# A change to a kernel

A Trainium2 kernel in raw Bass. Each change is traced through the code before it is run; then its result is given, and at the end why.

## The inputs

From the reference program:

~~~python
D_MODEL = 1024
BATCH = 1
SEQ = 512
DEPTH = 1
CHUNK = 64
N_META = 16
CONV_WIDTH = D_MODEL // 2
CONV_K = 3
SB_HEADS = 8
SB_HEAD_DIM = 64
SB_WIDTH = SB_HEADS * SB_HEAD_DIM
Q_BLOCK = 128
PEER_HEADS = 8
PEER_N_KEYS = 128
PEER_N_EXPERTS = PEER_N_KEYS * PEER_N_KEYS
PEER_TOPK = 16
PEER_KEY_DIM = 256
PEER_HALF = PEER_KEY_DIM // 2
PEER_TOKEN_BLOCK = 128
IN_WIDTH = 3 * CONV_WIDTH + 3 * SB_WIDTH + 2 * D_MODEL
EPS = 1e-6
kernel_name = "hybrid_conv_stickbreak_peer_block"
_drawn_inputs = setup_inputs
def setup_inputs(seed: int = 0) -> dict:
    key = jax.random.key(seed)
    ks = jax.random.split(key, 14)
    d = D_MODEL
    f32 = jnp.float32
    return {
        "x": jax.random.normal(ks[0], (BATCH, SEQ, d), f32),
        "meta": jax.random.normal(ks[1], (N_META, d), f32),
        "norm1_g": 1.0 + 0.05 * jax.random.normal(ks[2], (d,), f32),
        "w_in": jax.random.normal(ks[3], (d, IN_WIDTH), f32) * d ** -0.5,
        "conv_w": jax.random.normal(ks[4], (CONV_K, CONV_WIDTH), f32) * CONV_K ** -0.5,
        "w_branch_a": jax.random.normal(ks[5], (CONV_WIDTH, d), f32) * CONV_WIDTH ** -0.5,
        "w_branch_b": jax.random.normal(ks[6], (SB_WIDTH, d), f32) * SB_WIDTH ** -0.5,
        "w_out": jax.random.normal(ks[7], (d, d), f32) * d ** -0.5,
        "norm2_g": 1.0 + 0.05 * jax.random.normal(ks[8], (d,), f32),
        "peer_w_q": jax.random.normal(ks[9], (d, PEER_HEADS * PEER_KEY_DIM), f32) * d ** -0.5,
        "peer_subkeys": jax.random.normal(ks[10], (PEER_HEADS, 2, PEER_N_KEYS, PEER_HALF), f32) * PEER_HALF ** -0.5,
        "peer_u": jax.random.normal(ks[11], (PEER_N_EXPERTS, d), f32) * d ** -0.5,
        "peer_v": jax.random.normal(ks[12], (PEER_N_EXPERTS, d), f32) * 0.5,
        "final_g": 1.0 + 0.05 * jax.random.normal(ks[13], (d,), f32),
    }
def setup_inputs(seed=0):
    import zlib
    import numpy as np
    out = dict(_drawn_inputs(seed))
    spreads = {}
    factors = {}
    for name, (base, spread) in spreads.items():
        noise = np.random.default_rng([zlib.crc32(name.encode()), seed]).standard_normal(out[name].shape)
        drawn = base * np.exp(spread * noise) if base else spread * noise
        out[name] = __import__('jax').numpy.asarray(drawn.astype(out[name].dtype))
    for name, factor in factors.items():
        out[name] = (out[name] * factor).astype(out[name].dtype)
    return out
~~~

## The kernel

This version passes the check below. Parts that the changes do not touch are left out, as marked.

~~~python
from contextlib import ExitStack, contextmanager
import concourse.bass as bass
from concourse import mybir
F32 = mybir.dt.float32
U32 = mybir.dt.uint32
ALU = mybir.AluOpType
ACT = mybir.ActivationFunctionType
AX_X = mybir.AxisListType.X
P = 128
D = 1024
DC = D // P
SEQ = 512
TILES = SEQ // P
META = 16
PAD = P - META
CONV = 512
CC = CONV // P
PAIRS = 4
HEADS = 8
TOPK = 16
SEL = HEADS * TOPK
EPS = 1e-6
NEG = -3.0e38
GELU_A = 0.044715
GELU_B = 1.5957691216057308
UNIT_C, UNIT_G, UNIT_Q = 12, 16, 8
WR = 4
TURN_C, TURN_G, TURN_Q = UNIT_C // WR, UNIT_G // WR, UNIT_Q // WR
GROUP = (TILES - 1) * P
SB_HEADS = 8
BATCH = 4
NBATCH = SEL // BATCH
RING = 2 * BATCH
WOVEN = 28
EARLY = NBATCH - WOVEN
BY_DVE = {b: 2 for b in range(EARLY, EARLY + 4 + 8)}
class Chain:
    def __init__(self, eng, sem):
        self.eng, self.sem, self.base, self.k = eng, sem, 0, 0
    def link(self, ins):
        self.k += 1
        ins.then_inc(self.sem, 1)
        self.eng.wait_ge(self.sem, self.base + self.k)
    @contextmanager
    def loop(self, count, per):
        first = self.base + self.k
        with self.eng.Fori(0, count) as i:
            self.base, self.k = first + i * per, 0
            yield i
            assert self.k == per, f"{self.k} links in the loop's body"
        self.base, self.k = first + count * per, 0
def hybrid_block(nc, xT, x, g1, cw, g2, gf, sk, weights, table, out):
    with ExitStack() as ctx:
        def sb(name, shape, dt=F32):
            return ctx.enter_context(nc.sbuf_tensor(name, shape, dt))
        def sem(name):
            return ctx.enter_context(nc.semaphore(name))
# ... lines 58 to 64 left out
        g1_sb = sb("g1_sb", [P, DC])
        cw_sb = sb("cw_sb", [P, CC, 3])
# ... lines 67 to 81 left out
        sg = sb("sg", [P, 4 * P])
        mixT = sb("mixT", [P, 2, P])
        x1 = sb("x1", [P, 2, D])
# ... lines 85 to 102 left out
        idx = sb("idx", [P, 2, SEL], U32)
        gate = sb("gate", [P, 2, SEL])
        rows = sb("rows", [P, RING, 2 * D])
        stage_idx = sb("stage_idx", [P, 2, BATCH], U32)
        act = sb("act", [P, 2, BATCH])
        g_arg = sb("g_arg", [P, 2, BATCH])
        g_exp = sb("g_exp", [P, 2, BATCH])
        coef = sb("coef", [P, 2, BATCH])
        diag = sb("diag", [P, RING, P])
        pf = ctx.enter_context(nc.psum_tensor("pf", [P, 4, 512], F32))
        px = ctx.enter_context(nc.psum_tensor("px", [P, D], F32))
        py = ctx.enter_context(nc.psum_tensor("py", [P, D], F32))
        s_const = sem("s_const")
        s_masks = sem("s_masks")
        s_fill = sem("s_fill")
        w_in = [sem(f"w_in{i}") for i in range(WR)]
        x_in = sem("x_in")
        res_in = sem("res_in")
        sq_ready = sem("sq_ready")
        ssum_mm = sem("ssum_mm")
        rstd_ready = sem("rstd_ready")
        h_ready = sem("h_ready")
        c_mm = sem("c_mm")
        c_ev = sem("c_ev")
        cs_used = sem("cs_used")
        conv_done = sem("conv_done")
# ... lines 129 to 136 left out
        o_ev = sem("o_ev")
        gate_mm = sem("gate_mm")
        ge_ready = sem("ge_ready")
        br_mm = sem("br_mm")
        mix_ready = sem("mix_ready")
        x1_mm = sem("x1_mm")
        rs2_ready = sem("rs2_ready")
        h2_ready = sem("h2_ready")
# ... lines 145 to 166 left out
        def width(g):
            return P + META if g == 0 else GROUP
        def tokens(g):
            return P if g == 0 else GROUP
        def lo(g):
            return PAD if g == 0 else 0
        def col(f):
            return 0 if f == 0 else P * (f - 1)
        def h_tile(f):
            return hT[:, :, P:2 * P] if f == 0 else hT[:, :, col(f):col(f) + P]
        def first_turn(f):
            return (TURN_C + TURN_G + TURN_Q) * f if f < 2 else 2 * TURN_C + (TURN_G + TURN_Q) * f
        def gate_turn(f):
            return first_turn(f) + (TURN_C if f < 2 else 0)
        def by_dve(n):
            return BY_DVE.get(n, 0) if isinstance(n, int) else 0
        def by_dve_before(n):
            return sum(k for b, k in BY_DVE.items() if not isinstance(n, int) or b < n)
        def two_banks(u):
            b = 2 * (u % 2) if u < 6 else 0
            return pf[:, b:b + 2, :]
        acc = h2[:, 1, :]
        h2T = cs[:].rearrange("p a b n -> p (a b n)")[:, 0:D].rearrange("p (c n) -> p c n", c=DC)
        def logit_banks(f, h):
            e = h % 2
            return pf[:, 2 + e, :] if f < 2 else pf[:, 2 * e:2 * e + 2, :].rearrange("p b n -> p (b n)")
        w_unit = [wring[:, s, :].rearrange("p (c n) -> p c n", c=DC) for s in range(WR)]
        w_out_unit = wring[:, 3, :].rearrange("p (c n) -> p c n", c=2)
        def weave(chain, f, batch, before, after, links):
            peer = f > 0
            first = EARLY if f == 1 else 0
            per = links["batch"] * peer
            def step(phase, b, u, *args):
                before.get(phase, nothing)(f, *args)
                if peer:
                    batch(f - 1, first + b, u)
                after.get(phase, nothing)(f, *args)
            if f < 2:
                if f == 0:
                    before.get("head", nothing)(0)
                    after.get("head", nothing)(0)
                for b, units in enumerate(((0,), (1,), (2, 3), (4, 5))):
                    step("proj", b, b % 2, units)
                at, batches, units = 4, SB_HEADS, 6
            else:
                step("plain", 0, 0)
                at, batches, units = 1, SB_HEADS + 2, 0
            for n in range(SB_HEADS + 2):
                more = (6 + n,) if n < units else ()
                stages = [(h,) if 0 <= h < SB_HEADS else () for h in (n, n - 1, n - 2)]
                for phase, part in (("values", stages[2]), ("logits", stages[0]), ("proj", more)):
                    before.get(phase, nothing)(f, part)
                if peer and n < batches:
                    batch(f - 1, first + at + n, (at + n) % 2)
                for phase, part in (("values", stages[2]), ("sums", stages[1]), ("logits", stages[0]),
                                    ("weights", stages[1]), ("proj", more)):
                    after.get(phase, nothing)(f, part)
            at += batches
            before.get("prime", nothing)(f)
            with chain.loop(4, links["gates"] + 2 * per) as i:
                step("gates", at + 2 * i, at % 2, i)
                step("out", at + 1 + 2 * i, (at + 1) % 2, i)
            if f < 2:
                before.get("norm", nothing)(f)
                after.get("norm", nothing)(f)
            else:
                step("norm", 19, 1)
            if peer:
                with chain.loop(2, 4 * (links["topk"] + per)) as i:
                    for s in range(4):
                        step("topk", 20 + 4 * i + s, s % 2, 4 * i + s, s, i)
            else:
                for s in range(4):
                    step("topk", 0, 0, s, s, 0)
                before.get("head", nothing)(1)
                after.get("head", nothing)(1)
                before.get("start", nothing)(0)
                for s in range(4):
                    before.get("topk", nothing)(0, 4 + s, s, 1)
                    batch(0, s, s % 2)
                    after.get("topk", nothing)(0, 4 + s, s, 1)
        def tail(chain, j, batch, links):
            first = {0: NBATCH, TILES - 1: 0}.get(j, WOVEN)
            if first < NBATCH:
                with chain.loop((NBATCH - first) // 2, 2 * links["batch"]) as i:
                    for u in range(2):
                        batch(j, first + 2 * i + u, u)
        def program(chain, batch, before, after, links):
            weave(chain, 0, batch, before, after, links)
            for j in range(TILES):
                if j > 0:
                    before.get("start", nothing)(j)
                if j < TILES - 1:
                    weave(chain, j + 1, batch, before, after, links)
                tail(chain, j, batch, links)
                after.get("tile", nothing)(j)
        def nothing(*_):
            pass
        block = ctx.enter_context(nc.Block())
        @block.sync
        def _(sp_q):
            sp_q.dma_start(hT[:, :, PAD:2 * P], xT[:, :, 0:P + META]).then_inc(x_in, 16)
            sp_q.dma_start(g1_sb[:], g1).then_inc(s_const, 16)
            sp_q.dma_start(cw_sb[:], cw).then_inc(s_const, 16)
            for s in range(WR):
                sp_q.dma_start(wring[:, s, :], weights[s]).then_inc(w_in[s], 16)
            sp_q.dma_start(g2_b[:], g2.partition_broadcast(P)).then_inc(s_const, 16)
            sp_q.dma_start(gf_b[:], gf.partition_broadcast(P)).then_inc(s_const, 16)
            sp_q.dma_start(sk_sb[:], sk).then_inc(s_const, 16)
            def turn(unit, free):
                for s, (done, count) in enumerate(free):
                    sp_q.wait_ge(done, count)
                    src = weights[unit + s] if isinstance(unit, int) else \
                        weights[bass.ds(unit + s, 1)].rearrange("o p n -> (o p) n")
                    sp_q.dma_start(wring[:, s, :], src).then_inc(w_in[s], 16)
            for f in range(TILES):
                heads = [(q_mm, HEADS * f - WR + s + 1) for s in range(WR)]
                if f < 2:
                    if f > 0:
                        turn(0, heads)
                    with sp_q.Fori(1, TURN_C) as t:
                        turn(WR * t, [(c_mm, UNIT_C * f - WR + s + 1 + t * WR) for s in range(WR)])
                    turn(UNIT_C, [(c_mm, UNIT_C * f + UNIT_C - WR + s + 1) for s in range(WR)])
                else:
                    turn(UNIT_C, heads)
                with sp_q.Fori(1, TURN_G + 1) as t:
                    n = t + 4 * f
                    turn(UNIT_C + WR * t, [(gate_mm, n), (gate_mm, n), (br_mm, n), (x1_mm, n)])
                turn(UNIT_C + UNIT_G + WR, [(q_mm, HEADS * f + s + 1) for s in range(WR)])
        @block.gpsimd
        def _(pool):
            pool.wait_ge(s_fill, 1)
            nc.gpsimd.affine_select(out=ident[:], in_=ones[:], compare_op=ALU.is_equal, fill=0.0, base=0,
                                    pattern=[[-1, P]], channel_multiplier=1)
            nc.gpsimd.affine_select(out=neg_tri[:], in_=neg_ones[:], compare_op=ALU.is_ge, fill=0.0, base=0,
                                    pattern=[[-1, P]], channel_multiplier=1)
            nc.gpsimd.affine_select(out=past[:], in_=ones[:], compare_op=ALU.is_gt, fill=0.0, base=0,
                                    pattern=[[1, P]], channel_multiplier=-1)
            nc.gpsimd.iota(iota16[:], pattern=[[1, TOPK]], base=0, channel_multiplier=0,
                           allow_small_or_imprecise_dtypes=True).then_inc(s_masks, 1)
            def gather(j, b, u):
                n = NBATCH * j + b
                for s in range(BATCH):
                    slot = BATCH * u + s
                    if not (isinstance(n, int) and n < 2):
                        pool.wait_ge(v_done, BATCH * n - RING + s + 1)
                        pool.nop(nofuse=True)
                    nc.gpsimd.tensor_copy(stage_idx[:, u, s:s + 1], idx[:, j % 2, bass.ds(BATCH * b + s, 1)]).then_inc(st_idx, 1)
                    pool.wait_ge(st_idx, BATCH * n + s + 1)
                    pool.nop(nofuse=True)
                    nc.gpsimd.indirect_dma_start(
                        out=rows[:, slot, :], out_offset=None, in_=table,
                        in_offset=bass.IndirectOffsetOnAxis(ap=stage_idx[:, u, s:s + 1], axis=0),
                    ).then_inc(row_in[slot], 16)
            per_head = TOPK // BATCH
            def head_rows(j, h):
                pool.wait_ge(idx_ready, HEADS * j + h + 1)
                for b in range(per_head):
                    gather(j, per_head * h + b, b % 2)
            for j in range(TILES):
                if j == 0:
                    head_rows(0, 0)
                with pool.Fori(1 if j == 0 else 0, HEADS) as h:
                    head_rows(j, h)
        @block.scalar
        def _(eng):
            chain = Chain(eng, act_self)
            link = chain.link
            def activation(*a, **k):
                return nc.scalar.activation(*a, **k)
            def copy(o, i):
                return activation(o, i, ACT.Copy)
            def rsqrt_mean(dst, tmp, src):
                link(activation(tmp, src, ACT.Ln, scale=1.0 / D, bias=eps[:]))
                return activation(dst, tmp, ACT.Exp, scale=-0.5)
            def square(g):
                n = width(g)
                if g == 0:
                    eng.wait_ge(s_fill, 2)
                eng.wait_ge(x_in, 16 * (g + 1))
                for r in range(4):
                    if r >= 2:
                        eng.wait_ge(ssum_mm, 4 * g + r - 1)
                    dst = (h2 if r % 2 else x1)[:, 1, 0:2 * n].rearrange("p (c n) -> p c n", c=2)
                    activation(dst, hT[:, 2 * r:2 * r + 2, lo(g):lo(g) + n], ACT.Square).then_inc(sq_ready, 1)
            def head_scale(g):
                n = width(g)
                eng.wait_ge(ssum_mm, 4 * (g + 1))
                rsqrt_mean(rstd[:, 0:n], rstd[:, 0:n], pf[:, 0, 0:n]).then_inc(rstd_ready, 1)
                load_residual(g)
            def load_residual(f):
                if f >= 2:
                    eng.wait_ge(out_stored, 16 * (f - 1))
                eng.dma_start(x1[:, f % 2, :], x[P * f:P * (f + 1), :]).then_inc(res_in, 16)
            def proj(g, units):
                for u in units:
                    proj_unit(g, u)
            def proj_unit(g, u):
                n, t = width(g), tokens(g)
                bank = two_banks(u)
                new = bank[:, :, 0:n]
                eng.wait_ge(c_mm, UNIT_C * g + u + 1)
                if u < 2:
                    at = PAD if g == 0 else 2 * P
# ... lines 371 to 381 left out
                else:
# ... lines 383 to 386 left out
                    ins = copy(cs[:, u % 2, :, 0:n], new)
                ins.then_inc(c_ev, 1)
            def attn(f, heads):
                nk = f + 2
                if f >= 2 and 0 in heads:
                    load_residual(f)
                for h in heads:
                    s = sp[:, h % 2, 0:nk * P]
                    eng.wait_ge(z_mm, SB_HEADS * f + h + 1)
                    link(activation(s, logit_banks(f, h)[:, 0:nk * P], ACT.Abs))
                    link(activation(s, s, ACT.Exp, scale=-1.0))
                    activation(s, s, ACT.Ln, bias=1.0).then_inc(ln_ready, 1)
            def weights_of(f, heads):
                nk = f + 2
                for h in heads:
                    e = h % 2
                    last = sp[:, e, (nk - 1) * P:nk * P]
                    eng.wait_ge(mn_ready, SB_HEADS * f + h + 1)
                    activation(sp[:, e, 0:(nk - 1) * P], logit_banks(f, h)[:, 0:(nk - 1) * P], ACT.Exp)
                    activation(last, last, ACT.Exp).then_inc(ex_ready, 1)
            def attended(f, heads):
                for h in heads:
                    r = slice(64 * (h % 2), 64 * (h % 2) + 64)
                    eng.wait_ge(o_mm, SB_HEADS * f + h + 1)
                    copy(oT[r, h // 2, :], px[r, 0:P]).then_inc(o_ev, 1)
            def gates(f, d):
                eng.wait_ge(gate_mm, 4 * f + d + 1)
                link(activation(sg[:], pf[:, 0, :], ACT.Exp, scale=-1.0))
                link(activation(sg[:], sg[:], ACT.Ln, bias=1.0))
                activation(sg[:], sg[:], ACT.Exp, scale=-1.0).then_inc(ge_ready, 1)
            def norm(f):
                eng.wait_ge(x1_mm, 4 * (f + 1))
                copy(x1[:, f % 2, :], px[:])
                link(activation(h2[:, f % 2, :], px[:], ACT.Square, accum_out=ss2[:, 0:1]))
                rsqrt_mean(rs2[:, 0:1], ss2[:, 0:1], ss2[:, 0:1]).then_inc(rs2_ready, 1)
                if f == 0:
                    at = META + P
                    eng.dma_start(hT[:], xT[:, :, at:at + GROUP]).then_inc(x_in, 16)
            def transposed(f):
                eng.wait_ge(tr_mm, f + 1)
                eng.wait_ge(conv_done, 2 * min(f + 1, 2))
                copy(h2T, pf[:, 0:2, :].rearrange("p b (c n) -> p (b c) n", n=P)).then_inc(h2T_ready, 1)
            def query(f, h, s, i):
                eng.wait_ge(q_mm, HEADS * f + h + 1)
                copy(qh[:], pf[:, 2, 0:256]).then_inc(qh_ready, 1)
            def softmax(f, h, s, i):
                n = HEADS * f + h + 1
                eng.wait_ge(nm_ready, n)
                activation(esc[:], score[:], ACT.Exp, bias=nmax[:], accum_out=esum[:, 0:1]).then_inc(es_ready, 1)
            def batch(j, b, u):
                n = NBATCH * j + b
                eng.wait_ge(arg_ready, n + 1)
                activation(g_exp[:, u, :], g_arg[:, u, :], ACT.Exp, scale=-GELU_B).then_inc(gexp_ready, 1)
                eng.wait_ge(coef_ready, n + 1)
                if not (isinstance(n, int) and n < 2):
                    eng.wait_ge(v_done, BATCH * n - BATCH)
                for s in range(BATCH - by_dve(n)):
                    activation(diag[:, BATCH * u + s, :], ident[:], ACT.Copy,
                               scale=coef[:, u, s:s + 1]).then_inc(diag_ready, 1)
            def end_tile(j):
                eng.wait_ge(v_done, SEL * (j + 1))
                link(activation(h2[:, j % 2, :], py[:], ACT.Square, accum_out=ss2[:, 1:2]))
                rsqrt_mean(rs2[:, 1:2], ss2[:, 1:2], ss2[:, 1:2]).then_inc(rs3_ready, 1)
                eng.wait_ge(out_ready, j + 1)
                eng.dma_start(out[P * j:P * (j + 1), :], x1[:, j % 2, :]).then_inc(out_stored, 16)
            nc.scalar.preload_act_table_set("natural_log_exp_and_others")
            eng.wait_ge(s_masks, 1)
# ... lines 454 to 456 left out
                           "norm": transposed, "topk": softmax, "tile": end_tile},
# ... lines 458 to 460 left out
        def _(eng):
            chain = Chain(eng, dve_self)
            link = chain.link
            dve = nc.vector
            def head(g):
                n = width(g)
                eng.wait_ge(rstd_ready, g + 1)
                for c in range(DC):
                    h = hT[:, c, lo(g):lo(g) + n]
                    ins = dve.scalar_tensor_tensor(out=h, in0=h, scalar=g1_sb[:, c:c + 1], in1=rstd[:, 0:n],
                                                   op0=ALU.mult, op1=ALU.mult)
                ins.then_inc(h_ready, 1)
            def proj(g, units):
                for u in units:
                    if 6 <= u < 10:
                        convolve(g, u, u - 6)
                    elif u >= 10:
                        times_b(g, u, 2 * (u - 10))
            def convolve(g, u, i):
                n, t = width(g), tokens(g)
                off = n - t
                eng.wait_ge(c_ev, UNIT_C * g + u + 1)
                dve.tensor_copy(cu[:, 0:2], carry[:, i, :])
                dve.tensor_tensor(cu[:, 2:2 + n], cs[:, u % 2, 0, 0:n], cs[:, u % 2, 1, 0:n], ALU.mult).then_inc(cs_used, 1)
                eng.wait_ge(cs_used, 4 * g + i + 1)
                y = yaT[:, i, 0:t]
# ... lines 487 to 491 left out
            def times_b(g, u, i):
                n, t = width(g), tokens(g)
                eng.wait_ge(c_ev, UNIT_C * g + u + 1)
                y = yaT[:, i:i + 2, 0:t]
                dve.tensor_tensor(y, y, cs[:, u % 2, :, n - t:n], ALU.mult).then_inc(conv_done, 1)
            def attn(f, heads):
                nk = f + 2
                for h in heads:
                    s = sp[:, h % 2, 0:nk * P]
                    eng.wait_ge(ln_ready, SB_HEADS * f + h + 1)
                    link(dve.scalar_tensor_tensor(out=s, in0=logit_banks(f, h)[:, 0:nk * P], scalar=0.0, in1=s,
                                                  op0=ALU.max, op1=ALU.add))
                    dve.tensor_tensor(diagonal(f, h), diagonal(f, h), past[:], ALU.mult).then_inc(sp_ready, 1)
            def diagonal(f, h):
                return sp[:, h % 2, (f + 1) * P:(f + 2) * P]
            def sums(f, heads):
                for h in heads:
                    eng.wait_ge(tri_mm, SB_HEADS * f + h + 1)
                    dve.tensor_scalar(diagonal(f, h), logit_banks(f, h)[:, (f + 1) * P:(f + 2) * P], 0.0, None,
                                      ALU.min).then_inc(mn_ready, 1)
            def weights_of(f, heads):
                for h in heads:
                    eng.wait_ge(ex_ready, SB_HEADS * f + h + 1)
                    dve.tensor_tensor(diagonal(f, h), diagonal(f, h), past[:], ALU.mult).then_inc(at_ready, 1)
            def gates(f, d):
                n = 4 * f + d + 1
                eng.wait_ge(ge_ready, n)
                eng.wait_ge(br_mm, n)
                link(dve.tensor_tensor(sg[:], sg[:], pf[:, 1, :], ALU.mult))
                s4 = sg[:].rearrange("p (k g n) -> p k g n", k=2, g=2)
                dve.tensor_tensor(mixT[:], s4[:, :, 0, :], s4[:, :, 1, :], ALU.add).then_inc(mix_ready, 1)
            def norm(f):
                eng.wait_ge(rs2_ready, f + 1)
                if f == 0:
                    eng.wait_ge(s_const, 16 * 5)
                dve.scalar_tensor_tensor(out=h2[:, f % 2, :], in0=px[:], scalar=rs2[:, 0:1], in1=g2_b[:],
                                         op0=ALU.mult, op1=ALU.mult).then_inc(h2_ready, 1)
            def topk(f, h, s, i):
                n = HEADS * f + h + 1
                eng.wait_ge(sc_mm, n)
                eng.nop(nofuse=True)
                sc = pf[:, 3, 0:256].rearrange("p (t n) -> p t n", t=2)
                dve.max(tops[:, 0, 0:8], sc[:, 0, :])
                link(dve.max(tops[:, 1, 0:8], sc[:, 1, :]))
                eng.nop(nofuse=True)
                for t in range(2):
                    dve.max_index(topi[:, t, 0:8], tops[:, t, 0:8], sc[:, t, :])
                for t in range(2):
                    ins = dve.match_replace(rest[:, t, :], tops[:, t, 0:8], sc[:, t, :], NEG)
                ins.then_inc(sc_used, 1)
                eng.wait_ge(sc_used, n)
                eng.nop(nofuse=True)
                dve.max(tops[:, 0, 8:16], rest[:, 0, :])
                link(dve.max(tops[:, 1, 8:16], rest[:, 1, :]))
                eng.nop(nofuse=True)
                for t in range(2):
                    dve.max_index(topi[:, t, 8:16], tops[:, t, 8:16], rest[:, t, :])
                link(dve.tensor_tensor(cand[:].rearrange("p (a b) -> p a b", a=TOPK),
                                       tops[:, 0, :].unsqueeze(2).broadcast_to([P, TOPK, TOPK]),
                                       tops[:, 1, :].unsqueeze(1).broadcast_to([P, TOPK, TOPK]), ALU.add))
                dve.tensor_copy(topf[:], topi[:])
                link(dve.max(score[:, 0:8], cand[:]))
                dve.tensor_scalar(nmax[:], score[:, 0:1], -1.0, None, ALU.mult)
                dve.max_index(ci[:, 0:8], score[:, 0:8], cand[:])
                link(dve.match_replace(cand2[:], score[:, 0:8], cand[:], NEG))
                eng.nop(nofuse=True)
                dve.max(score[:, 8:16], cand2[:]).then_inc(nm_ready, 1)
                eng.wait_ge(nm_ready, n)
                eng.nop(nofuse=True)
                link(dve.max_index(ci[:, 8:16], score[:, 8:16], cand2[:]))
                dve.tensor_scalar(cab[:, 0, :], ci[:], 4, None, ALU.logical_shift_right)
                link(dve.tensor_scalar(cab[:, 1, :], ci[:], TOPK - 1, None, ALU.bitwise_and))
                link(dve.tensor_tensor(hit[:].rearrange("p t k j -> p (t k) j"),
                                       cab[:].rearrange("p t k -> p (t k)").unsqueeze(2).broadcast_to([P, 2 * TOPK, TOPK]),
                                       iota16[:].unsqueeze(1).broadcast_to([P, 2 * TOPK, TOPK]), ALU.is_equal))
                for t in range(2):
                    ins = dve.tensor_tensor(hit[:, t], hit[:, t], topf[:, t, :].unsqueeze(1).broadcast_to([P, TOPK, TOPK]), ALU.mult)
                link(ins)
                link(dve.tensor_reduce(picked[:], hit[:], AX_X, ALU.add))
                eng.wait_ge(es_ready, n)
                link(dve.reciprocal(esum[:, 1:2], esum[:, 0:1]))
                dve.tensor_scalar(gate[:, f % 2, bass.ds(TOPK * h, TOPK)], esc[:], esum[:, 1:2], None, ALU.mult)
                dve.scalar_tensor_tensor(out=idx[:, f % 2, bass.ds(TOPK * h, TOPK)], in0=picked[:, 0, :], scalar=128.0,
                                         in1=picked[:, 1, :], op0=ALU.mult, op1=ALU.add).then_inc(idx_ready, 1)
            def batch(j, b, u):
                n = NBATCH * j + b
                turn = (NBATCH // 2) * j + (b - u) // 2 if isinstance(b, int) else None
                for s in range(BATCH):
                    slot = BATCH * u + s
                    eng.wait_ge(row_in[slot], 16 * (turn + 1) if turn is not None else 8 * (n - u) + 16)
                    ins = dve.tensor_tensor_reduce(out=rows[:, slot, 0:D], in0=rows[:, slot, 0:D], in1=h2[:, j % 2, :],
                                                   scale=1.0, scalar=0.0, op0=ALU.mult, op1=ALU.add,
                                                   accum_out=act[:, u, s:s + 1])
                link(ins)
                a, arg, co = act[:, u, :], g_arg[:, u, :], coef[:, u, :]
                dve.tensor_tensor(co, a, gate[:, j % 2, bass.ds(BATCH * b, BATCH)], ALU.mult)
                link(dve.tensor_tensor(arg, a, a, ALU.mult))
                link(dve.tensor_scalar(arg, arg, GELU_A, 1.0, ALU.mult, ALU.add))
                dve.tensor_tensor(arg, arg, a, ALU.mult).then_inc(arg_ready, 1)
                eng.wait_ge(gexp_ready, n + 1)
                link(dve.tensor_scalar(a, g_exp[:, u, :], 1.0, None, ALU.add))
                link(dve.reciprocal(a, a))
                dve.tensor_tensor(co, co, a, ALU.mult).then_inc(coef_ready, 1)
                for i in range(by_dve(n)):
                    s, k = BATCH - by_dve(n) + i, by_dve_before(n) + i
                    row = rows[:, BATCH * u + s, D:2 * D]
                    if i == 0:
                        eng.wait_ge(coef_ready, n + 1)
                    if k == 0:
                        dve.tensor_scalar(acc, row, coef[:, u, s:s + 1], None, ALU.mult).then_inc(acc_done, 1)
                    else:
                        eng.wait_ge(acc_done, k)
                        dve.scalar_tensor_tensor(out=acc, in0=row, scalar=coef[:, u, s:s + 1], in1=acc,
                                                 op0=ALU.mult, op1=ALU.add).then_inc(acc_done, 1)
            def end_tile(j):
                eng.wait_ge(rs3_ready, j + 1)
                dve.scalar_tensor_tensor(out=x1[:, j % 2, :], in0=py[:], scalar=rs2[:, 1:2], in1=gf_b[:],
                                         op0=ALU.mult, op1=ALU.mult).then_inc(out_ready, 1)
            dve.memset(neg_ones[:], -1.0)
            dve.memset(ones[:], 1.0).then_inc(s_fill, 1)
            dve.memset(eps[:], EPS)
            dve.memset(hT[:, :, 0:PAD], 0.0)
            dve.memset(kT[:, :, 0:PAD], 0.0)
            dve.memset(carry[:], 0.0).then_inc(s_fill, 1)
            eng.wait_ge(s_fill, 2)
            eng.wait_ge(s_masks, 1)
            eng.wait_ge(s_const, 16 * 5)
            program(chain, batch,
                    before={"norm": norm},
                    after={"head": head, "proj": proj, "logits": attn, "sums": sums, "weights": weights_of, "gates": gates, "topk": topk, "tile": end_tile},
                    links={"batch": 5, "gates": 1, "topk": 11})
        @block.tensor
        def _(eng):
            chain = Chain(eng, None)
            mm = nc.tensor.matmul
            def weight(slot, turn):
                eng.wait_ge(w_in[slot], 16 * (turn + 1))
            def head(g):
                n = width(g)
                for r in range(4):
                    eng.wait_ge(sq_ready, 4 * g + r + 1)
                    for c in range(2):
                        ins = mm(pf[:, 0, 0:n], ones[:], (h2 if r % 2 else x1)[:, 1, c * n:(c + 1) * n],
                                 start=(r == 0 and c == 0), stop=(r == 3 and c == 1))
                    ins.then_inc(ssum_mm, 1)
            def proj(g, units):
                for u in units:
                    proj_unit(g, u)
            def proj_unit(g, u):
                n = width(g)
                slot = u % WR
                w = w_unit[slot]
                if u == 0:
                    eng.wait_ge(h_ready, g + 1)
                    if g > 0:
                        eng.wait_ge(sc_used, HEADS)
                if u >= 2:
                    eng.wait_ge(c_ev, UNIT_C * g + (u if u > 6 else u - 1))
                weight(slot, first_turn(g) + u // WR)
                if u in (2, 3):
# ... lines 652 to 660 left out
                ins.then_inc(c_mm, 1)
            def logits(f, heads):
                nk = f + 2
                for h in heads:
                    e = h % 2
                    r = slice(64 * e, 64 * e + 64)
                    if h < 2:
                        eng.wait_ge(c_ev, 6 + UNIT_C * min(f, 1))
                    for m in range(nk):
                        ins = mm(logit_banks(f, h)[:, m * P:(m + 1) * P], kT[r, h // 2, m * P:(m + 1) * P],
                                 qT[r, h // 2, col(f):col(f) + P],
                                 start=(m % 4 == 0), stop=False, skip_group_check=True)
                    ins.then_inc(z_mm, 1)
            def attn(f, heads):
                nk = f + 2
                for h in heads:
                    e = h % 2
                    eng.wait_ge(sp_ready, SB_HEADS * f + h + 1)
                    for m in range(nk):
                        mm(logit_banks(f, h)[:, m * P:(m + 1) * P], neg_tri[:], sp[:, e, m * P:(m + 1) * P],
# ... lines 681 to 685 left out
                    ins.then_inc(tri_mm, 1)
            def values(f, heads):
                nk = f + 2
                for h in heads:
                    e = h % 2
                    r = slice(64 * e, 64 * e + 64)
                    if h >= 2:
                        eng.wait_ge(o_ev, SB_HEADS * f + h - 1)
                    eng.wait_ge(at_ready, SB_HEADS * f + h + 1)
                    for m in range(nk):
                        ins = mm(px[r, 0:P], v[:, m, 64 * h:64 * h + 64], sp[:, e, m * P:(m + 1) * P],
                                 start=(m == 0), stop=(m == nk - 1))
                    ins.then_inc(o_mm, 1)
            def prime(f):
                if f == 1:
                    eng.wait_ge(acc_done, sum(BY_DVE.values()))
                    for half in range(2):
                        mm(py[:, 512 * half:512 * half + 512], ident[:], acc[:, 512 * half:512 * half + 512],
                           start=False, stop=False, skip_group_check=True)
                eng.wait_ge(res_in, 16 * (f + 1))
                eng.wait_ge(o_ev, SB_HEADS * (f + 1))
                eng.wait_ge(conv_done, 2 * min(f + 1, 2))
                for half in range(2):
                    mm(px[:, 512 * half:512 * half + 512], ident[:], x1[:, f % 2, 512 * half:512 * half + 512],
                       start=True, stop=False, skip_group_check=True)
            def gates(f, d):
                for k in range(2):
                    weight(k, gate_turn(f) + d)
                    for half in range(2):
                        for c in range(DC):
                            ins = mm(pf[:, 0, (2 * k + half) * P:(2 * k + half + 1) * P],
                                     w_unit[k][:, c, half * P:(half + 1) * P], h_tile(f)[:, c, :],
                                     start=(c == 0), stop=(c == DC - 1))
                ins.then_inc(gate_mm, 1)
                weight(2, gate_turn(f) + d)
                for k in range(2):
                    for g, src in enumerate((yaT[:, :, col(f):col(f) + P], oT)):
                        for c in range(CC):
                            ins = mm(pf[:, 1, (2 * k + g) * P:(2 * k + g + 1) * P],
                                     w_unit[2][:, CC * g + c, k * P:(k + 1) * P], src[:, c, :],
                                     start=(c == 0), stop=(c == CC - 1))
                ins.then_inc(br_mm, 1)
            def out_product(f, d):
                n = 4 * f + d + 1
                eng.wait_ge(mix_ready, n)
                weight(3, gate_turn(f) + d)
                for k in range(2):
                    for half in range(2):
                        ins = mm(px[:, 512 * half:512 * half + 512], mixT[:, k, :],
                                 w_out_unit[:, k, 512 * half:512 * half + 512],
                                 start=False, stop=False, skip_group_check=True)
                ins.then_inc(x1_mm, 1)
            def norm(f):
                eng.wait_ge(h2_ready, f + 1)
                for c in range(DC):
                    ins = nc.tensor.transpose(pf[:, c // 4, (c % 4) * P:(c % 4 + 1) * P], h2[:, f % 2, c * P:(c + 1) * P], ident[:])
                ins.then_inc(tr_mm, 1)
            def topk(f, h, s, i):
                n = HEADS * f + h + 1
                eng.wait_ge(h2T_ready, f + 1)
                weight(s, gate_turn(f) + TURN_G + i)
                for t in range(2):
                    for c in range(DC):
                        ins = mm(pf[:, 2, t * P:(t + 1) * P], w_unit[s][:, c, t * P:(t + 1) * P], h2T[:, c, :],
                                 start=(c == 0), stop=(c == DC - 1))
                ins.then_inc(q_mm, 1)
                eng.wait_ge(qh_ready, n)
                if not (f == 0 and s == 0):
                    eng.wait_ge(sc_used, n - 1)
                elif i > 0:
                    eng.wait_ge(sc_used, 4 * i)
                for t in range(2):
                    ins = mm(pf[:, 3, t * P:(t + 1) * P], qh[:, t * P:(t + 1) * P],
                             sk_sb[:, bass.ds(2 * h + t, 1), :].rearrange("p o n -> p (o n)"), start=True, stop=True)
                ins.then_inc(sc_mm, 1)
            def start_tile(j):
                eng.wait_ge(h2T_ready, j + 1)
                if j > 0:
                    eng.wait_ge(out_ready, j)
                for half in range(2):
                    mm(py[:, 512 * half:512 * half + 512], ident[:], x1[:, j % 2, 512 * half:512 * half + 512],
                       start=True, stop=False, skip_group_check=True)
            def batch(j, b, u):
                n = NBATCH * j + b
                for s in range(BATCH - by_dve(n)):
                    eng.wait_ge(diag_ready, BATCH * n - by_dve_before(n) + s + 1)
                    for half in range(2):
                        ins = mm(py[:, 512 * half:512 * half + 512], diag[:, BATCH * u + s, :],
                                 rows[:, BATCH * u + s, D + 512 * half:D + 512 * half + 512],
                                 start=False, stop=False, skip_group_check=True)
                    ins.then_inc(v_done, 1)
                for i in range(by_dve(n)):
                    eng.wait_ge(acc_done, by_dve_before(n) + i + 1)
                    mm(px[:, D - 1:D], ident[:], ones[:, 0:1], start=True, stop=True).then_inc(v_done, 1)
            eng.wait_ge(s_masks, 1)
            eng.wait_ge(s_fill, 2)
            eng.wait_ge(s_const, 16 * 5)
            program(chain, batch,
                    before={"head": head, "proj": proj, "logits": logits, "values": values, "prime": prime, "gates": gates,
                            "out": out_product, "topk": topk, "start": start_tile},
                    after={"logits": attn, "norm": norm},
                    links={"batch": 0, "gates": 0, "topk": 0})
def weight_units(np, w_in, w_branch_a, w_branch_b, w_out, w_q):
    def unit(w, *cols):
        return np.concatenate([w[:, a:b].reshape(-1, P, b - a) for a, b in cols], axis=2).transpose(1, 0, 2)
    def halves(at):
        return [unit(w_in, (at + 256 * i, at + 256 * i + 256)) for i in range(2)]
    units = halves(2048) + halves(2560) + halves(1536)
    units += [unit(w_in, (512 + P * i, 640 + P * i), (1024 + P * i, 1152 + P * i)) for i in range(4)]
    units += halves(0)
    for d in range(4):
        for k in range(2):
            at = P * (2 * d + k)
            units.append(unit(w_in, (3072 + at, 3072 + at + P), (4096 + at, 4096 + at + P)))
        cols = (256 * d, 256 * d + 256)
        units.append(np.concatenate([unit(w_branch_a, cols), unit(w_branch_b, cols)], axis=1))
        units.append(w_out[256 * d:256 * d + 256].reshape(2, P, D).transpose(1, 0, 2))
    units += [unit(w_q, (256 * h, 256 * h + 256)) for h in range(HEADS)]
    return np.ascontiguousarray(np.stack([u.reshape(P, 2048) for u in units]))
def kernel(**inputs):
    import numpy as np
    import concourse.bacc as bacc
    from concourse.bass_utils import run_bass_kernel_spmd
    a = {k: np.asarray(t) for k, t in inputs.items()}
# ... lines 810 to 823 left out
    aps = [nc.dram_tensor(k, t.shape, F32, kind="ExternalInput").ap() for k, t in arrays.items()]
    out = nc.dram_tensor("out", (SEQ, D), F32, kind="ExternalOutput").ap()
# ... lines 826 to 829 left out
~~~

## The check

Each version is built for the chip and then run in the instruction-level simulator with its race detector on. The run must end, and the outputs must be finite and agree with the reference within bounds. A version can fail by a data race, a semaphore race, a deadlock, NaN or inf, wrong values, a read of memory that it has not written, or a refusal by the build. The simulator fills memory that was never written with NaN and refuses most reads of bytes that still belong to an earlier tile. The race detector takes semaphore waits and drains, with what follows from them, as order. Queue order serves between TensorE's matmuls and transposes, except in the row-tile case below; on another engine it does not order a compute instruction's write after an earlier compute instruction's read, whatever the distance. It also counts as data races, when nothing orders them, two engines on one PSUM bank and 32-partition quadrant, reads included; two matmuls from different row tiles of one tiling mode into one bank and quadrant; and two Pool instructions in which different Q7 cores both read or both write the same 16 partitions, the cores being counted from each operand's start partition. A wait on an engine's compute instruction covers its earlier compute instructions. Most reads of SBUF or PSUM bytes last written under another tensor's name are refused, padding included.

## Change 1, to the kernel above

~~~diff
--- before.py
+++ after.py
@@ -33,7 +33,8 @@
 RING = 2 * BATCH
 WOVEN = 28
 EARLY = NBATCH - WOVEN
-BY_DVE = {b: 2 for b in range(EARLY, EARLY + 4 + 8)}
+FIRST_AT = 4
+BY_DVE = {b: 4 if b < EARLY + 4 else 3 for b in range(EARLY, EARLY + 4 + 8)}
 class Chain:
     def __init__(self, eng, sem):
         self.eng, self.sem, self.base, self.k = eng, sem, 0, 0
@@ -112,6 +113,7 @@
         pf = ctx.enter_context(nc.psum_tensor("pf", [P, 4, 512], F32))
         px = ctx.enter_context(nc.psum_tensor("px", [P, D], F32))
         py = ctx.enter_context(nc.psum_tensor("py", [P, D], F32))
+        taps_in = sem("taps_in")
         s_const = sem("s_const")
         s_masks = sem("s_masks")
         s_fill = sem("s_fill")
@@ -221,11 +223,17 @@
                 for phase, part in (("values", stages[2]), ("sums", stages[1]), ("logits", stages[0]),
                                     ("weights", stages[1]), ("proj", more)):
                     after.get(phase, nothing)(f, part)
+                if n == SB_HEADS:
+                    after.get("gate units", nothing)(f, 0)
             at += batches
             before.get("prime", nothing)(f)
-            with chain.loop(4, links["gates"] + 2 * per) as i:
-                step("gates", at + 2 * i, at % 2, i)
-                step("out", at + 1 + 2 * i, (at + 1) % 2, i)
+            step("gates", at, at % 2, 0)
+            step("out", at + 1, (at + 1) % 2, 0)
+            at += 2
+            with chain.loop(TURN_G - 1, links["gates"] + 2 * per) as i:
+                before.get("gate units", nothing)(f, 1 + i)
+                step("gates", at + 2 * i, at % 2, 1 + i)
+                step("out", at + 1 + 2 * i, (at + 1) % 2, 1 + i)
             if f < 2:
                 before.get("norm", nothing)(f)
                 after.get("norm", nothing)(f)
@@ -236,15 +244,18 @@
                     for s in range(4):
                         step("topk", 20 + 4 * i + s, s % 2, 4 * i + s, s, i)
             else:
-                for s in range(4):
-                    step("topk", 0, 0, s, s, 0)
-                before.get("head", nothing)(1)
-                after.get("head", nothing)(1)
-                before.get("start", nothing)(0)
-                for s in range(4):
-                    before.get("topk", nothing)(0, 4 + s, s, 1)
-                    batch(0, s, s % 2)
-                    after.get("topk", nothing)(0, 4 + s, s, 1)
+                for h in range(HEADS):
+                    if h == 6:
+                        before.get("head", nothing)(1)
+                    if h == HEADS - 1:
+                        after.get("head", nothing)(1)
+                    b = h - FIRST_AT
+                    if b == 0:
+                        before.get("start", nothing)(0)
+                    before.get("topk", nothing)(0, h, h % 4, h // 4)
+                    if 0 <= b < EARLY:
+                        batch(0, b, b % 2)
+                    after.get("topk", nothing)(0, h, h % 4, h // 4)
         def tail(chain, j, batch, links):
             first = {0: NBATCH, TILES - 1: 0}.get(j, WOVEN)
             if first < NBATCH:
@@ -266,8 +277,8 @@
         @block.sync
         def _(sp_q):
             sp_q.dma_start(hT[:, :, PAD:2 * P], xT[:, :, 0:P + META]).then_inc(x_in, 16)
-            sp_q.dma_start(g1_sb[:], g1).then_inc(s_const, 16)
-            sp_q.dma_start(cw_sb[:], cw).then_inc(s_const, 16)
+            sp_q.dma_start(g1_sb[:], g1).then_inc(taps_in, 16)
+            sp_q.dma_start(cw_sb[:], cw).then_inc(taps_in, 16)
             for s in range(WR):
                 sp_q.dma_start(wring[:, s, :], weights[s]).then_inc(w_in[s], 16)
             sp_q.dma_start(g2_b[:], g2.partition_broadcast(P)).then_inc(s_const, 16)
@@ -291,7 +302,7 @@
                     turn(UNIT_C, heads)
                 with sp_q.Fori(1, TURN_G + 1) as t:
                     n = t + 4 * f
-                    turn(UNIT_C + WR * t, [(gate_mm, n), (gate_mm, n), (br_mm, n), (x1_mm, n)])
+                    turn(UNIT_C + WR * t, [(gate_mm, n), (gate_mm, n), (br_mm, 2 * n), (x1_mm, n)])
                 turn(UNIT_C + UNIT_G + WR, [(q_mm, HEADS * f + s + 1) for s in range(WR)])
         @block.gpsimd
         def _(pool):
@@ -416,9 +427,10 @@
                 activation(sg[:], sg[:], ACT.Exp, scale=-1.0).then_inc(ge_ready, 1)
             def norm(f):
                 eng.wait_ge(x1_mm, 4 * (f + 1))
-                copy(x1[:, f % 2, :], px[:])
                 link(activation(h2[:, f % 2, :], px[:], ACT.Square, accum_out=ss2[:, 0:1]))
                 rsqrt_mean(rs2[:, 0:1], ss2[:, 0:1], ss2[:, 0:1]).then_inc(rs2_ready, 1)
+                eng.wait_ge(h2_ready, f + 1)
+                copy(x1[:, f % 2, :], px[:])
                 if f == 0:
                     at = META + P
                     eng.dma_start(hT[:], xT[:, :, at:at + GROUP]).then_inc(x_in, 16)
@@ -516,14 +528,15 @@
             def gates(f, d):
                 n = 4 * f + d + 1
                 eng.wait_ge(ge_ready, n)
-                eng.wait_ge(br_mm, n)
-                link(dve.tensor_tensor(sg[:], sg[:], pf[:, 1, :], ALU.mult))
-                s4 = sg[:].rearrange("p (k g n) -> p k g n", k=2, g=2)
-                dve.tensor_tensor(mixT[:], s4[:, :, 0, :], s4[:, :, 1, :], ALU.add).then_inc(mix_ready, 1)
+                for k in range(2):
+                    eng.wait_ge(br_mm, 2 * n - 1 + k)
+                    s = sg[:, 2 * P * k:2 * P * (k + 1)]
+                    link(dve.tensor_tensor(s, s, pf[:, 1 + k, 0:2 * P], ALU.mult))
+                    dve.tensor_tensor(mixT[:, k, :], s[:, 0:P], s[:, P:2 * P], ALU.add).then_inc(mix_ready, 1)
             def norm(f):
                 eng.wait_ge(rs2_ready, f + 1)
                 if f == 0:
-                    eng.wait_ge(s_const, 16 * 5)
+                    eng.wait_ge(s_const, 16 * 3)
                 dve.scalar_tensor_tensor(out=h2[:, f % 2, :], in0=px[:], scalar=rs2[:, 0:1], in1=g2_b[:],
                                          op0=ALU.mult, op1=ALU.mult).then_inc(h2_ready, 1)
             def topk(f, h, s, i):
@@ -615,11 +628,11 @@
             dve.memset(carry[:], 0.0).then_inc(s_fill, 1)
             eng.wait_ge(s_fill, 2)
             eng.wait_ge(s_masks, 1)
-            eng.wait_ge(s_const, 16 * 5)
+            eng.wait_ge(taps_in, 16 * 2)
             program(chain, batch,
                     before={"norm": norm},
                     after={"head": head, "proj": proj, "logits": attn, "sums": sums, "weights": weights_of, "gates": gates, "topk": topk, "tile": end_tile},
-                    links={"batch": 5, "gates": 1, "topk": 11})
+                    links={"batch": 5, "gates": 2, "topk": 11})
         @block.tensor
         def _(eng):
             chain = Chain(eng, None)
@@ -708,7 +721,10 @@
                 for half in range(2):
                     mm(px[:, 512 * half:512 * half + 512], ident[:], x1[:, f % 2, 512 * half:512 * half + 512],
                        start=True, stop=False, skip_group_check=True)
-            def gates(f, d):
+            def gate_units(f, d):
+                if isinstance(d, int):
+                    if f < 2:
+                        eng.wait_ge(c_ev, UNIT_C * (f + 1))
                 for k in range(2):
                     weight(k, gate_turn(f) + d)
                     for half in range(2):
@@ -717,19 +733,20 @@
                                      w_unit[k][:, c, half * P:(half + 1) * P], h_tile(f)[:, c, :],
                                      start=(c == 0), stop=(c == DC - 1))
                 ins.then_inc(gate_mm, 1)
+            def branches(f, d):
                 weight(2, gate_turn(f) + d)
                 for k in range(2):
                     for g, src in enumerate((yaT[:, :, col(f):col(f) + P], oT)):
                         for c in range(CC):
-                            ins = mm(pf[:, 1, (2 * k + g) * P:(2 * k + g + 1) * P],
+                            ins = mm(pf[:, 1 + k, g * P:(g + 1) * P],
                                      w_unit[2][:, CC * g + c, k * P:(k + 1) * P], src[:, c, :],
                                      start=(c == 0), stop=(c == CC - 1))
-                ins.then_inc(br_mm, 1)
+                    ins.then_inc(br_mm, 1)
             def out_product(f, d):
                 n = 4 * f + d + 1
-                eng.wait_ge(mix_ready, n)
                 weight(3, gate_turn(f) + d)
                 for k in range(2):
+                    eng.wait_ge(mix_ready, 2 * n - 1 + k)
                     for half in range(2):
                         ins = mm(px[:, 512 * half:512 * half + 512], mixT[:, k, :],
                                  w_out_unit[:, k, 512 * half:512 * half + 512],
@@ -750,6 +767,8 @@
                                  start=(c == 0), stop=(c == DC - 1))
                 ins.then_inc(q_mm, 1)
                 eng.wait_ge(qh_ready, n)
+                if f == 0 and s == 0:
+                    eng.wait_ge(s_const, 16 * 3)
                 if not (f == 0 and s == 0):
                     eng.wait_ge(sc_used, n - 1)
                 elif i > 0:
@@ -779,11 +798,10 @@
                     mm(px[:, D - 1:D], ident[:], ones[:, 0:1], start=True, stop=True).then_inc(v_done, 1)
             eng.wait_ge(s_masks, 1)
             eng.wait_ge(s_fill, 2)
-            eng.wait_ge(s_const, 16 * 5)
             program(chain, batch,
-                    before={"head": head, "proj": proj, "logits": logits, "values": values, "prime": prime, "gates": gates,
-                            "out": out_product, "topk": topk, "start": start_tile},
-                    after={"logits": attn, "norm": norm},
+                    before={"head": head, "proj": proj, "logits": logits, "values": values, "prime": prime,
+                            "gate units": gate_units, "gates": branches, "out": out_product, "topk": topk, "start": start_tile},
+                    after={"logits": attn, "gate units": gate_units, "norm": norm},
                     links={"batch": 0, "gates": 0, "topk": 0})
 def weight_units(np, w_in, w_branch_a, w_branch_b, w_out, w_q):
     def unit(w, *cols):
~~~

### Trace

1. The hunks in order.
- `BY_DVE`: batches 4..7 give all 4 rows to VectorE, 8..15 give 3 (was 2); `FIRST_AT = 4`. Touches `acc`, `acc_done`, `diag_ready`, `v_done`.
- New semaphore `taps_in`.
- `weave`: "gate units" for d=0 after step n=8; first gates/out pair peeled; loop of 3. Touches `pf` bank 0.
- f=0 topk: `head(1)` split over h=6 and h=7; start at h=4.
- SP: `g1`, `cw` go to `taps_in`; slot 2 refill waits `br_mm` at 2n.
- ScalarE `norm`: `copy(x1, px)` moved behind `h2_ready`.
- VectorE `gates`: two halves, banks 1 and 2, two `mix_ready` each; `s_const` 48; `links["gates"]` 2.
- TensorE: `gates` split into `gate_units` and `branches`; per-k waits in `out_product`; `s_const` wait moved into `topk`.

2. Constants. `taps_in` gets two DMAs, and the wait is the full 32. `s_const` gets `g2_b`, `gf_b`, `sk_sb`: 48, waited in VectorE `norm(0)` and TensorE `topk` at s=0, before `sk_sb` is read. No printed TensorE line reads `g1_sb` or `cw_sb`. Both waits are full totals.

3. `BY_DVE` counts. Total 16+24 = 40. Batch 4: ScalarE makes no diag, TensorE makes 4 dummy matmuls, `v_done` +4. Batch 8: TensorE waits `diag_ready` 32−16+1 = 17; ScalarE has made 16 (batches 0..3) plus 1. Batch 16 (f=1, after prime): 64−40+1 = 25; made 16+8 = 24, plus 1. Counts agree. `prime(1)` waits `acc_done` 40, reached at batch 15. The peeled steps use batches 16, 17 as ints, `by_dve` 0; loop batches 18..23 use `by_dve_before` = 40. The refill of a slot waits `v_done`, whose dummy matmul waits `acc_done` of that row, so the rows are protected.

4. First `acc` write. `acc = h2[:, 1, :]` is now written in batch 4 at k=0 after `coef_ready`. `square(1)` writes `h2[:, 1]` and TensorE `head(1)` reads it. VectorE `head(1)` waited `rstd_ready` 2, which follows `ssum_mm` 8, at h=7, before batch 4. Ordered.

5. Is bank 0 free for the early `gate_units(f, 0)` at n=8? For f<2 logits use banks 2, 3; units u≥6 use banks 0, 1, and `eng.wait_ge(c_ev, UNIT_C * (f + 1))` covers the last ScalarE copy. For f≥2, even heads use banks 0–1. The last even head is 6: ScalarE `weights_of(6)` at n=7 reads the bank, `ex_ready`, VectorE `at_ready`; TensorE `values(6)` at n=8 "before" waits `at_ready`, and precedes `gate_units`. VectorE `sums(6)` precedes `at_ready` on its engine. Closed by that wait. Head 7 is in banks 2–3 or 3.

6. Weights for the early unit. Slots 0, 1 at `gate_turn(f)`: for f<2 the refill waits `c_mm` 9, 10 (units 8, 9, at n=2, 3); for f≥2 it waits `q_mm` of the previous tile. No cycle. Slot 2 refill at t=1 waits `br_mm` 2, both halves of d=0.

7. Later gate units. `gate_units(f, 1)` follows `out_product(f, 0)`, which waits `mix_ready` 2n−1 and 2n; these follow `ge_ready`, so ScalarE has read bank 0. ScalarE's rewrite of `sg` waits `gate_mm` n+1, after the last VectorE read. `mixT[:, k]` rewrite waits `br_mm`, incremented by a matmul after the `out_product` readers; matmuls complete in program order (the Trainium skill, PSUM — Partial Sum Buffer).

8. Branches into bank 2. At d=0 `prime` waits `o_ev` 8(f+1), after all heads' bank readers. For d≥1 bank 1+k is rewritten after `mix_ready` of both halves. VectorE reads bank 1 while TensorE writes bank 2, ScalarE bank 0: distinct banks. Layout: `sg` half k holds g=0,1 at columns 0:128, 128:256, matching `pf[:, 1 + k, g*P:]`. Two groups in one bank run one after the other, each with `start`. Links: 2+2·5 = 12 per trip, equal to two `link` calls and two batches. Batch numbering for f=2: at 11, peeled 11, 12, loop 13..18, norm 19.

9. `head(1)` move. TensorE `head(1)` at h=6 writes bank 0, after `h2T_ready` 1. ScalarE's `before` dictionary is left out (lines 454–456), as are parts of attn, convolve, kernel and proj_unit. `square(1)` writes `x1[:, 1]`, `h2[:, 1]`; `head_scale(1)` with `load_residual(1)` follows `ssum_mm` 8. TensorE's wait on `sq_ready` 5..8 at h=6 depends only on ScalarE reaching h=6, which needs batch 1 and `topk(5)`, both issued earlier on TensorE. No cycle in printed lines.

10. The moved copy: does `px` still have one engine at a time? VectorE `norm` reads `px` after `rs2_ready`; the copy waits `h2_ready`, so those are serial. Who reads `x1[:, f%2]`? `start_tile` waits `h2T_ready`, incremented by `transposed`, a later ScalarE instruction, which covers the copy.

11. Who writes `px` next, and is it behind the copy? Before, `rs2_ready` followed the copy, and TensorE `norm` waited `h2_ready`, so everything after TensorE `norm` was behind it. Now `h2_ready` precedes the copy. For f<2, TensorE runs `norm` then `topk`, whose first line waits `h2T_ready` f+1; the dummy `px[:, D-1:D]` matmuls and `values` come later. For f≥2, `step("norm", 19, 1)`: TensorE runs batch 19 (writes `py`; n = 51 or 83, `by_dve` 0), then `norm`, then `topk` with the same wait. Closed by `h2T_ready`.

12. The copy's write to `x1[:, f%2]` against earlier readers. `prime` read it on TensorE; `x1_mm` 4(f+1) is waited at the top of `norm`. Any deadlock? ScalarE "before norm" now waits `h2_ready`; VectorE's `norm` is also "before", needing only `rs2_ready`. At f=0 the `hT` reload is issued after; its readers (`gate_units` d=3) are covered by `x1_mm` 4.

13. Dummy matmuls on `px` bank 1 against other engines. Batches 4..15 run in f=1; `attended` reads `px[r, 0:P]`, bank 0 of `px`; dummy is column 1023, second bank. All finish before `prime(1)`, which restarts both banks. Batch 15 sits at n=7. Its `start` clears only that bank's bits.

14. Diag reuse with skipped rows. ScalarE waits `v_done` 4n−4 before rewriting diag slots; `v_done` still rises 4 per batch in order. `coef[:, u]` rewrite at batch n+2: ScalarE readers covered by `gexp_ready` n+2 waited in batch n+1; VectorE readers of `coef` in batch n are covered by links of batch n+1.

15. A build matter: `if f == 0 and s == 0` uses Python ints. `eng.wait_ge(br_mm, 2*n - 1 + k)` with a loop register is the same arithmetic form as `first + i * per`. `gate_units` in the loop gets `1 + i`, not an int, so the `c_ev` wait is skipped as intended.

16. Weighing. No printed access was left unordered and counts agree. The riskiest new accesses are the early bank-0 write in `gate_units`, closed by the `at_ready` wait in `values` and the `c_ev` wait, and the moved `px` copy, closed by `eng.wait_ge(h2T_ready, f + 1)`. The forecast is a pass.

Verdict before the run: it passes the check (chance of passing: 72 in 100).

### Result

The version passed the check.

## Why change 1 passed

A near version failed with a data race:

~~~text
PsumBankConflict: PSUM bank conflict (core 0): DVE READ(px) and the earlier Activation READ(px) both use PSUM bank 4, partitions 0-31, and nothing orders them: the earlier instruction is Activation instruction #83 and engine DVE is only synchronized with Activation instructions through #82.
Prior Instruction I-1954 : ACT Activation out=[dt.float32@x1_set:[[2048, 128], [1, 1024]]] in=[dt.float32@px_set:[[1024, 128], [1, 1024]], 0, 1, 0] func=ActivationFunctionType.Copy 
[cut]
~~~

From that version to this one:

~~~diff
--- before.py
+++ after.py
@@ -430,4 +430,5 @@
                 link(activation(h2[:, f % 2, :], px[:], ACT.Square, accum_out=ss2[:, 0:1]))
                 rsqrt_mean(rs2[:, 0:1], ss2[:, 0:1], ss2[:, 0:1]).then_inc(rs2_ready, 1)
+                eng.wait_ge(h2_ready, f + 1)
                 copy(x1[:, f % 2, :], px[:])
                 if f == 0:
~~~

The tightest spot is the moved `copy(x1[:, f % 2, :], px[:])` in ScalarE's `norm`. In the kernel before the change it came ahead of the activation that increments `rs2_ready`, so VectorE's `eng.wait_ge(rs2_ready, f + 1)` covered it. The change puts the copy after that increment. ScalarE and VectorE's `scalar_tensor_tensor(..., in0=px[:], ...)` could then read `px` together.

The deciding rule comes from the check and from the Trainium skill, PSUM — Partial Sum Buffer: two engines on one bank and quadrant collide, even when both only read. The message agrees with that page.

`eng.wait_ge(h2_ready, f + 1)` holds the copy until VectorE's read is complete. The near version lacks that line, and its message names this pair. I-1954 is a Copy from `px` into `x1`, Activation #83, and DVE is synchronized only through #82, likely the Exp that carries `rs2_ready`. Bank 4 is likely the first bank of `px`, after the four banks of `pf`.

The later side is closed too. TensorE next writes `px` only after `eng.wait_ge(h2T_ready, f + 1)`, and `transposed` raises that semaphore after the copy. Behaviour on the chip: not run.

The trace in hindsight. Step 10 decided it: "the copy waits `h2_ready`, so those are serial" names the line whose absence made the near version fail. Step 11 closed the writer side.

Step 6 is false in part: "for f<2 the refill waits `c_mm` 9, 10" holds for f=0 only. For f=1 the counts are 12+8+1 = 21 and 22. Its "waits `br_mm` 2" is likewise the count at f=0 only: `2 * n` with n = 1 + 4f gives 2 + 8f.

Step 9 rested on ScalarE's left-out `before` dictionary. Step 15 rested on a guess that the builder accepts `2 * n - 1 + k` with a loop register. The pass settles both for the build and the simulator. Two further sentences say "only" too freely. In step 9, `square(1)` also waits `x_in` 32 and, from r = 2, `ssum_mm` 5 and 6, which TensorE's own `head(1)` raises at r = 0 and 1; there is still no cycle. In step 12, VectorE's `norm` at f=0 also waits `s_const` 48, whose DMAs are issued with no wait before them. The trace named no fault.

To carry over. When a PSUM read is moved past the instruction that increments a semaphore, list the other engines that this semaphore releases onto the same bank and quadrant, readers included, and find the wait that now orders them. Then check that the next TensorE write to that bank is still ordered after the moved read: by a wait on it or on a compute instruction issued after it on the same engine, directly or through another engine's waits, or by a drain with what follows from it.
